# A change to a kernel

A Trainium2 kernel in Tile. Each change is traced through the code before it is run; then its result is given, and at the end why.

## The inputs

From the reference program:

~~~python
D_MODEL = 1024
BATCH = 1
SEQ = 256
DEPTH = 2
HEAD_DIM = 64
NA_HEADS = 8
NA_WIDTH = NA_HEADS * HEAD_DIM
GRID_W = 64
NA_KH_MAX = 8
NA_KW = 16
NA_QCOLS = 16
NA_KCOLS = NA_QCOLS + NA_KW
SW_HEADS = 8
SW_KV_HEADS = 2
SW_GROUP = SW_HEADS // SW_KV_HEADS
SW_WIDTH = SW_HEADS * HEAD_DIM
SW_KV_WIDTH = SW_KV_HEADS * HEAD_DIM
SW_WINDOW = 128
SW_BLOCK = 128
ROT_DIM = HEAD_DIM // 4
ROPE_THETA = 500000.0
OFF_QNA = NA_WIDTH
OFF_KNA = 2 * NA_WIDTH
OFF_VNA = 3 * NA_WIDTH
OFF_QSW = OFF_VNA + SW_WIDTH
OFF_KSW = OFF_QSW + SW_KV_WIDTH
OFF_VSW = OFF_KSW + SW_KV_WIDTH
N_BRANCHES = 2
PROJ_COLS = OFF_VSW + N_BRANCHES * D_MODEL
D_FF_DENSE = 2816
N_EXPERTS = 8
TOP_K = 2
D_FF_EXPERT = 3584
N_DENSE_LAYERS = (DEPTH + 1) // 2
N_MOE_LAYERS = DEPTH // 2
DEEPNORM_ALPHA = (2 * DEPTH) ** 0.25
DEEPNORM_BETA = (8 * DEPTH) ** -0.25
LN_EPS = 1e-5
NEG_INF = -1e30
kernel_name = "hybrid_natten_swa_moe_deepnorm"
~~~

The reference program's inputs, by name, type and shape:

~~~text
x: float32 [1, 256, 1024]
emb_ln_g: float32 [1024]
emb_ln_b: float32 [1024]
w_in: float32 [2, 1024, 4352]
b_gate: float32 [2, 2048]
na_rpb: float32 [2, 8, 15, 31]
sw_sink: float32 [2, 8]
w_branch_na: float32 [2, 512, 1024]
w_branch_sw: float32 [2, 512, 1024]
w_out: float32 [2, 1024, 1024]
ln1_g: float32 [2, 1024]
ln1_b: float32 [2, 1024]
ffn_w_gate: float32 [1, 1024, 2816]
ffn_w_up: float32 [1, 1024, 2816]
ffn_w_down: float32 [1, 2816, 1024]
moe_router: float32 [1, 1024, 8]
moe_w_gate: float32 [1, 8, 1024, 3584]
moe_w_up: float32 [1, 8, 1024, 3584]
moe_w_down: float32 [1, 8, 3584, 1024]
ln2_g: float32 [2, 1024]
ln2_b: float32 [2, 1024]
~~~

## The kernel

This version passes the check below. Parts that the changes do not touch are left out, as marked.

~~~python
import math
from contextlib import ExitStack
import numpy as np
import concourse.bass as bass
import concourse.tile as tile
from concourse import mybir
from concourse.bass import ds
from concourse._compat import with_exitstack
F32 = mybir.dt.float32
F32R = mybir.dt.float32r
BF16 = mybir.dt.bfloat16
I32 = mybir.dt.int32
AF = mybir.ActivationFunctionType
OP = mybir.AluOpType
AX = mybir.AxisListType
S, D, DEPTH = 256, 1024, 2
KC = D // 128
HD = 64
NH = 8
GRID_W, NA_KW = 64, 16
PROJ = 4352
FD, FE, NE = 2816, 3584, 8
ALPHA = (2 * DEPTH) ** 0.25
EPS = 1e-5
NEG = -1e30
RPB_R, RPB_C = 15, 31
TAB = 5 * RPB_C + 64
EARLY, LAST = (1, 5), 4
PE, ACT, DVE = (mybir.EngineType.PE, mybir.EngineType.Activation, mybir.EngineType.DVE)
SA, SB = 64, 32
SLOTS = SA + SB
C_COS, C_SIN, C_SWM, C_NAM, C_TRI, C_IOTA, C_LOW, C_ID, C_END = np.cumsum(
# ... lines 33 to 45 left out
    st = np.clip(qc - NA_KW // 2, 0, GRID_W - NA_KW)
# ... lines 47 to 54 left out
def tile_encoder(ctx: ExitStack, tc: tile.TileContext, x_in, emb_g, emb_b, w_in, b_gate, na_rpb, sw_sink,
# ... lines 56 to 59 left out
    cp = ctx.enter_context(tc.tile_pool(name="consts", bufs=1))
    wp = ctx.enter_context(tc.tile_pool(name="weights", bufs=4))
    xp = ctx.enter_context(tc.tile_pool(name="xres", bufs=1))
    bp = ctx.enter_context(tc.tile_pool(name="branches", bufs=1))
    rp = ctx.enter_context(tc.tile_pool(name="route", bufs=1))
    sp = ctx.enter_context(tc.tile_pool(name="small", bufs=4))
    pp = ctx.enter_context(tc.tile_pool(name="psum", bufs=4, space=bass.MemoryType.PSUM))
    def mm_bank():
        return pp.tile([128, 512], F32, tag="mm", name="mm")
    def acc_bank(i):
        return pp.tile([128, 512], F32, tag=f"a{i}", name=f"a{i}", bufs=1)
    flip = [0]
    part = [0]
    def part_tile(shape, name, step=1, dt=F32):
        k = (part[0] + 1) % 2
        part[0] += step
        return sp.tile(shape, dt, tag=f"part{k}", name=name, bufs=1)
    def tr_bank():
        flip[0] ^= 1
        return acc_bank(2 + flip[0])
    def y_bank():
        flip[0] ^= 1
        return acc_bank(flip[0])
    xt = xp.tile([128, 2, D], F32, name="x")
# ... lines 84 to 86 left out
    pcol = cp.tile([128, 96], F32, name="pcol")
    ident = cp.tile([128, 128], F32, name="ident")
# ... lines 89 to 91 left out
    cst = cp.tile([128, C_ID - C_TRI], F32, name="cst")
# ... lines 93 to 95 left out
    sinks = cp.tile([128, DEPTH, NH], F32, name="sinks")
    def late_loads():
        nc.sync.dma_start(cst, consts_in[:, C_TRI:C_ID])
        nc.sync.dma_start(sinks, sw_sink.rearrange("l h -> (l h)").partition_broadcast(128))
    ones = rp.tile([128, 128], BF16, name="ones")
    pool.memset(ones, 1.0)
    def warm(n):
        ps = mm_bank().rearrange("p (a b) -> p a b", a=4)
        for _ in range(n):
            pe.matmul(ps, ones, ones[:, None, :].to_broadcast([128, 4, 128]), start=True, stop=True)
    eps = cp.tile([128, 1], F32, name="eps")
    dve.memset(eps, EPS)
    hold = []
    def hold_back(n, a, v):
        hold[:] = [n, a.ins, v.ins]
# ... lines 111 to 115 left out
    only_extra = [None]
    def raw_tile(room=None, dt=F32):
        turn[0] += 1
        if room is None and rooms:
            p, tag, bufs = rooms[turn[0] % len(rooms)]
            return p.tile([128, 2048], dt, tag=tag, name="raw", **bufs)
        if room:
            return extra[0].tile([128, 2048], dt, tag="xraw", name="xraw")
        return wp.tile([128, 2048], dt, tag="raw", name="raw")
    def split_tile(name):
        nth[0] += 1
        if nth[0] // 2 % 4 == 3:
            return wp.tile([128, 2048], F32R, tag=name + "4", name=name, bufs=1)
        return wp.tile([128, 2048], F32R, tag=name, name=name, bufs=3)
    def load_w(src, a, b, loads=1, splits=1):
# ... lines 131 to 135 left out
        behind, after = hold and hold[0] <= 0, hold[1:]
# ... lines 137 to 153 left out
        return hi, lo
    def load_raw(src, a, b, loads=1):
        raw = raw_tile(only_extra[0])[:, :a * b].rearrange("p (a b) -> p a b", a=a)
        for i in range(0, a, a // loads):
            nc.sync.dma_start(raw[:, i:i + a // loads], src[:, i:i + a // loads])
        return raw
    def mm3(o, lh, ll, rh, rl, first, last):
        pe.matmul(o, lh, rh, start=first, stop=False)
        pe.matmul(o, lh, rl, start=False, stop=False)
        pe.matmul(o, ll, rh, start=False, stop=last)
    sq = []
    def ln_stats(v):
        st = sp.tile([128, 2, 6], F32, name="bnst")
        mv = sp.tile([128, 2], F32, name="bnmv")
        rs = sp.tile([128, 1], F32, name="bnrs")
        for i in range(2):
            dve.bn_stats(st[:, i], v[:, i * 512:(i + 1) * 512])
        dve.bn_aggr(mv, st)
        sq[:] = [act.activation(rs, mv[:, 1:2], AF.Sqrt, bias=eps)]
        return mv[:, 0:1], rs
    def ln_norm(v, stats):
        mean, rs = stats
        dve.reciprocal(rs, rs)
        return sq[0], dve.tensor_scalar(v, v, mean, rs, op0=OP.subtract, op1=OP.mult)
    def bcast(v, eng=pool):
        g = xp.tile([128, D], F32, tag="gb", name="gb", bufs=1)
        eng.dma_start(g, v.partition_broadcast(128))
        return g
    def ln_apply(x, g, bsrc, eng):
        for t in range(2):
            eng.tensor_mul(x[:, t], x[:, t], g)
        b = bcast(bsrc)
        for t in range(2):
            eng.tensor_add(x[:, t], x[:, t], b)
    def ln_col(ln, c):
        return pcol[:, ln * 16 + c:ln * 16 + c + 1], pcol[:, ln * 16 + 8 + c:ln * 16 + 9 + c]
    def new_xT():
        return (xp.tile([128, KC, S], F32R, tag="xTh", name="xTh"),
                xp.tile([128, KC, S], F32R, tag="xTl", name="xTl"))
    def to_xT(x, ln, t, hi, lo, full=None, mid=None):
        tk = slice(t * 128, (t + 1) * 128)
# ... lines 195 to 220 left out
    def finish(x, accs, t, free):
        for n in range(2):
            sl = x[:, t, n * 512:(n + 1) * 512]
            dve.scalar_tensor_tensor(sl, sl, ALPHA, accs[2 * t + n], op0=OP.mult, op1=OP.add)
        a, v = ln_norm(x[:, t], ln_stats(x[:, t]))
        if t:
            hold_back(free, a, v)
    def mixer(l, xh, xl, rest, x, mp, close_attention, early):
        ap = open_pool("att%d" % l, 1, "right")
        win = w_in[l].rearrange("(c p) n -> p c n", p=128)
        att = ap.tile([128, C_TRI], F32, name="att")
# ... lines 232 to 234 left out
        nam = att[:, C_NAM:C_TRI]
        def load_cols(c0, n):
            return [load_w(win[:, kh * 4:kh * 4 + 4, c0:c0 + n], 4, n) for kh in range(2)]
        def proj_x(ws, n, t, evict, between=None):
            ps = mm_bank()[:, :n]
            tk = slice(t * 128, (t + 1) * 128)
            with ExitStack() as es:
                for c in range(KC):
                    wh, wl = ws[c // 4]
                    if between and c == 2:
                        es.enter_context(tc.manual_schedule(engines={PE}))
                        between()
                    mm3(ps, xh[:, c, tk], xl[:, c, tk], wh[:, c % 4], wl[:, c % 4], c == 0, c == 7)
            return evict(t, ps)
        def proj_w(c0, evict):
            wh, wl = load_w(win[:, :, c0:c0 + 256], 8, 256)
            ps = mm_bank().rearrange("p (m s) -> p m s", m=2)
            for m in range(2):
                for c in range(KC):
                    cs = slice(m * 128, (m + 1) * 128)
                    mm3(ps[:, m], wh[:, c, cs], wl[:, c, cs], xh[:, c], xl[:, c], c == 0, c == 7)
            evict(ps)
        qksw = ap.tile([128, 2, 10, HD], F32, tag="qksw", name="qksw")
        vsw = ap.tile([128, 2, 2, HD], F32, name="vsw")
        vna = ap.tile([128, 2, NH, HD], F32, name="vna")
        qkT = ap.tile([128, 2, 4, S], F32, tag="qkT", name="qkT")
        qsT = ap.tile([128, 4, S], F32, name="qsT")
        ksT = ap.tile([128, 2, S], F32, name="ksT")
        gates = [mp.tile([128, 2, S], F32, tag="gm", name="gate", bufs=8) for _ in range(8)]
        def ev_kv(t, ps):
            act.activation(qksw[:, t, 8:10].rearrange("p h d -> p (h d)"), ps[:, :128], AF.Copy)
            return act.activation(vsw[:, t].rearrange("p h d -> p (h d)"), ps[:, 128:256], AF.Copy)
        def ev_q(t, ps):
            act.activation(qksw[:, t, 0:8].rearrange("p h d -> p (h d)"), ps, AF.Copy, scale=0.125)
        def ev_vna(t, ps):
            return act.activation(vna[:, t].rearrange("p h d -> p (h d)"), ps, AF.Copy)
# ... lines 271 to 295 left out
        rope = ap.tile([128, 3, 2, 10, 8], F32, tag="pt", name="rope", bufs=2)
# ... lines 297 to 303 left out
        kdup = ap.tile([128, 2, 2, 2, HD], F32, tag="pt", name="kdup", bufs=2)
# ... lines 305 to 314 left out
        def backward(v):
            return v.rearrange("p k (b s) -> p (k b) s", s=64)[:, :, ::-1]
        def scores(qT, kT, sc, add, sink):
# ... lines 318 to 324 left out
            nm = sp.tile([128, 4], F32, name="nm")
            sc4 = sc.rearrange("p i t s -> p (i t) s")
            den = sp.tile([128, 4], F32, name="den")
            rec = sp.tile([128, 4], F32, name="rec")
# ... lines 329 to 336 left out
            if sink is not None:
                es = sp.tile([128, 4], F32, name="es")
# ... lines 339 to 344 left out
        def attend(sc, v, yh, yl, rev=False):
            pts = []
            for i in range(2):
# ... lines 348 to 351 left out
                pt = ap.tile([128, 2, S], F32, tag="pt", name="pt", bufs=2)
# ... lines 353 to 357 left out
            def out():
                yb = y_bank()[:, :S]
                for kc in range(2):
                    for i in range(2):
                        pe.matmul(yb[i * 64:(i + 1) * 64], v(kc, i), pts[i][:, kc], start=kc == 0, stop=kc == 1)
                act.activation(yh, yb, AF.Copy)
                dve.tensor_sub(yl, yb, yh)
            return out
        sw = bp.tile([128, 2, 4, S], F32R, tag="br0", name="sw")
        na = bp.tile([128, 2, 4, S], F32R, tag="br1", name="na")
        swh, swl, nah, nal = sw[:, 0], sw[:, 1], na[:, 0], na[:, 1]
        def sw_scores(c):
            sc = ap.tile([128, 2, 2, S], F32, tag="sc", name="sc", bufs=3)
            scores(qsT[:, c], ksT[:, c // 2], sc, swm, sinks[:, l, 2 * c:2 * c + 2, None])
            return lambda: attend(sc, lambda kc, i: vsw[:, kc, c // 2], swh[:, c], swl[:, c])
        def na_table(h):
            tab = xp.tile([128, 4, TAB], F32, tag="gb", name="tab", bufs=1)
            for r in range(2):
                off = ((l * NH + h) * RPB_R + 5 - r) * RPB_C + 15 - 63
                pool.dma_start(tab[r * 64:(r + 1) * 64],
                               bass.AP(tensor=na_rpb.tensor, offset=na_rpb.offset + off,
                                       ap=[[1, 64], [RPB_R * RPB_C, 4], [1, TAB]]))
            return tab
        def na_bias(c, tab):
            if c:
                sc = ap.tile([128, 2, 2, S], F32, tag="sc", name="nb", bufs=3)
            else:
                sc = ap.tile([128, 2, 2, S], F32, tag="qksw", name="nb0")
            for qt in range(2):
                h = 2 * (c % 2)
                v = tab[:, h:h + 2, 62 * (1 - qt):62 * (1 - qt) + 157]
                v = bass.AP(tensor=v.tensor, offset=v.offset, ap=[v.ap[0], v.ap[1], [RPB_C, 4], [1, 64]])
                pool.tensor_add(sc[:, :, qt].rearrange("p i (k c) -> p i k c", k=4), v,
                                nam[:, None, None, :].to_broadcast([128, 2, 4, 64]))
            return sc
        def na_scores(c, sc):
            scores(qkT[:, 0, c], qkT[:, 1, c], sc, None, None)
            return lambda: attend(sc, lambda kc, i: vna[:, kc, 2 * c + i], nah[:, c], nal[:, c], True)
        def ev_qk(c):
            o = qkT[:, c // 2, 2 * (c % 2):2 * (c % 2) + 2]
            if c >= 2:
                return lambda ps: act.activation(o, ps, AF.Copy)
            return lambda ps: act.activation(o.rearrange("p k (b s) -> p (k b) s", s=64), backward(ps), AF.Copy,
                                             scale=0.125)
        def ev_gate(j):
            def ev(ps):
                for m in range(2):
                    b, g = divmod(2 * j + m, 8)
                    act.activation(gates[g][:, b], ps[:, m], AF.Identity,
                                   bias=pcol[:, 64 + l * 16 + 2 * j + m:65 + l * 16 + 2 * j + m])
            return ev
# ... lines 409 to 425 left out
        for n in range(2):
            ws = [load_w(wb[l].rearrange("(c p) n -> p c n", p=128)[:, :, n * 512:(n + 1) * 512], 4, 512)
                  for wb in (w_bna, w_bsw)]
            for mi in range(4):
# ... lines 430 to 439 left out
                mg = mp.tile([128, 2, S], F32R, tag="gm", name="merged", bufs=8)
# ... lines 441 to 446 left out
        def product(t, n, c):
            tk = slice(t * 128, (t + 1) * 128)
            wh, wl = wos[n][c // 4]
            mm3(accs[2 * t + n], merged[c][:, 0, tk], merged[c][:, 1, tk], wh[:, c % 4], wl[:, c % 4], c == 0, c == 7)
# ... lines 451 to 456 left out
        with tc.manual_schedule(engines={PE}):
# ... lines 458 to 466 left out
    def open_pool(name, bufs, side):
        es = ExitStack()
        p = es.enter_context(tc.tile_pool(name=name, bufs=bufs, side=side, reuse_waits="tile"))
        pools[name] = es
        return p
    def dense_ffn(x, xh, xl, rest, fp, early):
        wg = ffn_g[0].rearrange("(c p) n -> p c n", p=128)
        wu = ffn_u[0].rearrange("(c p) n -> p c n", p=128)
        wd = ffn_d[0].rearrange("(c p) n -> p c n", p=128)
        accs = [acc_bank(i) for i in range(4)]
        NJ = FD // 256
        def load_gu(j):
            return [load_w(w[:, :, j * 256:(j + 1) * 256], 8, 256) for w in (wg, wu)]
        def new_h():
            return (fp.tile([128, 2, S], F32R, name="hh", bufs=4), fp.tile([128, 2, S], F32R, name="hl", bufs=4))
        def first():
# ... lines 483 to 486 left out
            for t in range(2):
# ... lines 488 to 496 left out
                h = fp.tile([128, S], F32, name="h", bufs=3)
# ... lines 498 to 510 left out
        def gate_up(j):
            ws = load_gu(j)
            hh, hl = new_h()
            for m in range(2):
                cs = slice(m * 128, (m + 1) * 128)
                ps = mm_bank().rearrange("p (b s) -> p b s", b=2)
                for b, (wh, wl) in enumerate(ws):
                    for c in range(KC):
                        mm3(ps[:, b], wh[:, c, cs], wl[:, c, cs], xh[:, c], xl[:, c], c == 0, c == 7)
                h = fp.tile([128, S], F32, name="h", bufs=3)
                act.activation(h, ps[:, 0], AF.Silu)
                dve.tensor_mul(h, h, ps[:, 1])
                act.activation(hh[:, m], h, AF.Copy)
                dve.tensor_sub(hl[:, m], h, hh[:, m])
            return hh, hl
        def load_d(j):
            return load_w(wd[:, 2 * j:2 * j + 2], 2, 1024)
        def down(j, t, h, d):
            tk = slice(t * 128, (t + 1) * 128)
            (hh, hl), (dh, dl) = h, d
            for n in range(2):
                ns = slice(n * 512, (n + 1) * 512)
                for m in range(2):
                    mm3(accs[2 * t + n], hh[:, m, tk], hl[:, m, tk], dh[:, m, ns], dl[:, m, ns],
                        j == 0 and m == 0, j == NJ - 1 and m == 1)
        steps = first()
        hs = [next(steps)]
# ... lines 538 to 559 left out
    def early(ln):
        nxt[:] = new_xT()
        yield to_xT(xt, ln, 0, *nxt)
    def rest(ln, g, b):
        def part():
            out = to_xT(xt, ln, 1, *xT)
            if ln == 0:
                return lambda: ln_apply(xt, bcast(g, nc.sync), b, pool)
            hold_back(0, *out)
            ln_apply(xt, bcast(g), b, pool)
            return out[0]
        return part
    ln_norm(xt[:, 0], ln_stats(xt[:, 0]))
    nxt[:] = new_xT()
    with tc.manual_schedule(engines={PE, ACT, DVE}):
# ... lines 575 to 579 left out
    with tc.tile_pool(name="mix0", bufs=1) as mp:
        mixer(0, *xT, rest(0, emb_g, emb_b), xt, mp, lambda ap: pools["att0"].close(), early(1))
    xT = list(nxt)
    with tc.tile_pool(name="ffn0", bufs=1) as fp:
# ... lines 584 to 586 left out
    def prefetch_room(ap):
        pools["att1"].close()
        extra.append(open_pool("wextra", 7, "right"))
        ctx.push(pools["wextra"])
        rt["wr"] = wr = xp.tile([128, KC, 32], F32, tag="gb", name="wr", bufs=1)
        pool.memset(wr, 0.0)
        pool.dma_start(wr[:, :, 0:NE], router[0].rearrange("(c p) e -> p c e", p=128))
    trib = rp.tile([128, 128], BF16, name="trib")
    pool.tensor_copy(trib, tri)
    lg = rp.tile([128, 2, NE], F32, name="lg")
    rank = rp.tile([128, 2, NE], F32, name="rank")
    Ab = rp.tile([128, 2, NE], BF16, name="Ab")
    A = rp.tile([128, 2, NE], F32, name="A")
    pos = rp.tile([128, 2, NE], F32, name="pos")
    cnt_f = rp.tile([128, NE], F32, name="cnt_f")
    def route(t):
        tk = slice(t * 128, (t + 1) * 128)
        if not t:
            rt["xth"] = bp.tile([128, 2, D], F32R, tag="br0", name="xth")
            rt["xtl"] = bp.tile([128, 2, D], F32R, tag="br1", name="xtl")
            rt["xfull"] = xp.tile([128, KC, S], F32, tag="xTh", name="xfull")
# ... lines 608 to 613 left out
        ps = mm_bank()
# ... lines 615 to 620 left out
        ps = mm_bank()[:, :128]
# ... lines 622 to 625 left out
        this = lg[:, t, :, None].to_broadcast([128, NE, NE])
        other = lg[:, t, None, :].to_broadcast([128, NE, NE])
        dve.tensor_tensor(eq, other, this, op=OP.is_equal)
        dve.tensor_tensor(gt, other, this, op=OP.is_gt)
# ... lines 630 to 635 left out
        ps = mm_bank()
# ... lines 637 to 647 left out
    with tc.tile_pool(name="mix1", bufs=1, reuse_waits="tile") as mp:
        mixer(1, *xT, rest(2, ln2_g[0], ln2_b[0]), xt, mp, prefetch_room, routed)
    ep = ctx.enter_context(tc.tile_pool(name="moe", bufs=1, reuse_waits="tile"))
    xth, xtl = rt["xth"], rt["xtl"]
    def route_weights():
        oh = [ep.tile([128, 2, NE], F32, name=f"oh{i}") for i in range(2)]
        v = [ep.tile([128, 2], F32, name=f"v{i}") for i in range(2)]
        tmp = ep.tile([128, 2, NE], F32, name="rt_tmp")
        for i in range(2):
            dve.tensor_scalar(oh[i], rank, float(i), None, op0=OP.is_equal)
            dve.tensor_mul(tmp, oh[i], lg)
            dve.reduce_sum(v[i], tmp, axis=AX.X)
        w1 = ep.tile([128, 2], F32, name="w1")
        e2 = v[1]
        dve.tensor_sub(e2, v[1], v[0])
        act.activation(e2, e2, AF.Exp)
        dve.tensor_scalar(w1, e2, 1.0, None, op0=OP.add)
        dve.reciprocal(w1, w1)
        dve.tensor_mul(e2, e2, w1)
        comb = ep.tile([128, 2, NE], F32, name="comb")
        dve.tensor_mul(comb, oh[0], w1[:, :, None].to_broadcast([128, 2, NE]))
        dve.tensor_mul(tmp, oh[1], e2[:, :, None].to_broadcast([128, 2, NE]))
        dve.tensor_add(comb, comb, tmp)
        return comb
    FIXED = 2
    RANK_AT = [3, 0, 4, 1, 2, 5]
    WIDE = [True] * FIXED + [r < 3 for r in RANK_AT]
    def take_turns(comb):
        n, own = NE - FIXED, slice(FIXED, NE)
        who = ep.tile([128, n], I32, name="who")
        cap, left = (ep.tile([128, NE], F32, name=v) for v in ("cap", "left"))
        cmax = ep.tile([128, 1], F32, name="cmax")
        cmi = ep.tile([128, 1], I32, name="cmi")
        c = cnt_f[:, own]
        this, other = c[:, :, None].to_broadcast([128, n, n]), c[:, None, :].to_broadcast([128, n, n])
        g, q = (ep.tile([128, n, n], F32, name="turn%d" % i) for i in range(2))
        dve.tensor_tensor(q, other, this, op=OP.is_equal)
        dve.tensor_tensor(g, other, this, op=OP.is_gt)
        dve.tensor_tensor(q, q, low[:, own, own], op=OP.mult)
        dve.tensor_add(g, g, q)
        rk = ep.tile([128, n], F32, name="turn_rk")
        dve.tensor_reduce(rk, g, axis=AX.X, op=OP.add)
        for i, r in enumerate(RANK_AT):
            dve.tensor_scalar(g[:, i], rk, float(r), None, op0=OP.is_equal)
        res = []
        for k, v in enumerate((pos, comb)):
            o = ep.tile([128, 2, NE], F32, name="turn_v%d" % k)
            dve.tensor_copy(o[:, :, 0:FIXED], v[:, :, 0:FIXED])
            for t in range(2):
                dve.tensor_mul(q, g, v[:, t, None, own].to_broadcast([128, n, n]))
                dve.tensor_reduce(o[:, t, own], q, axis=AX.X, op=OP.add)
            res.append(o)
        dve.tensor_mul(q, g, iota[:, None, FIXED - 1:NE - 1].to_broadcast([128, n, n]))
        at = ep.tile([128, n], F32, name="turn_at")
        dve.tensor_reduce(at, q, axis=AX.X, op=OP.add)
        dve.tensor_copy(who, at)
        dve.memset(cap, float(SLOTS))
        dve.tensor_scalar(cap[:, own], rk, sum(WIDE) - FIXED - 0.5, float(SB), op0=OP.is_lt, op1=OP.mult)
        dve.tensor_scalar(cap[:, own], cap[:, own], float(SA), None, op0=OP.add)
        dve.tensor_sub(left, cnt_f, cap)
        dve.reduce_max(cmax, left, axis=AX.X)
        dve.tensor_scalar(cmi, cmax, float(SLOTS), None, op0=OP.add)
        return res[0], res[1], who, cap, cmi
    def gather(S_sel, n, bank=lambda c2: mm_bank()):
        gx = xp.tile([128, KC, 256], F32, tag="xTh", name="gx")[:, :, :n]
        pss = {}
        def token_tile(c2, t):
            if not t:
                pss[c2] = bank(c2).rearrange("p (c s) -> p c s", c=2)[:, :, :n]
            for i in range(2):
                c = 2 * c2 + i
                for k, src in enumerate((xth, xtl)):
                    pe.matmul(pss[c2][:, i], src[:, t, c * 128:(c + 1) * 128], S_sel[:, t], start=i + k + t == 0,
                              stop=i + k + t == 3)
        def out(c2):
            g, b = ln_col(3, 2 * c2)
            act.activation(gx[:, 2 * c2], pss[c2][:, 0], AF.Identity, bias=b, scale=g)
            g, b = ln_col(3, 2 * c2 + 1)
            dve.tensor_scalar(gx[:, 2 * c2 + 1], pss[c2][:, 1], g, b, op0=OP.mult, op1=OP.add)
        def step(c2):
            for t in range(2):
                token_tile(c2, t)
            out(c2)
        return gx, [lambda c2=c2: step(c2) for c2 in range(KC // 2)], (token_tile, out)
    def select(S_sel, sl, pcols, ts=(0, 1)):
        for t in ts:
            dve.tensor_scalar(S_sel[:, t, sl], iota, pcols(t), None, op0=OP.is_equal)
    SLICES = [(0, 1024), (1024, 1024), (2048, 1024), (3072, 512)]
    LASTJ = len(SLICES) - 1
    pack = {}
    def new_pack():
        pk = xp.tile([128, 2, 256], F32, tag="gb", name="pack", bufs=1)
        pool.tensor_copy(pk[:, 1, 0:128].rearrange("p (a s) -> p a s", a=2),
                         iota[:, None, 0:SA].to_broadcast([128, 2, SA]))
        pool.tensor_copy(pk[:, 1, 128:256].rearrange("p (a s) -> p a s", a=4),
                         iota[:, None, SA:SLOTS].to_broadcast([128, 4, SB]))
        pack["hbT"], pack["rows"] = pk[:, 0], pk[:, 1]
    def expert_start(pcols, wide=True):
        S2 = part_tile([128, 2, 256], "S2", dt=F32R)
        na = 1 + wide
        for t in range(2):
            dve.tensor_scalar(S2[:, t, 0:128 * na], pack["rows"][:, 0:128 * na], pcols(t), None, op0=OP.is_equal)
        ps = mm_bank().rearrange("p (a s) -> p a s", a=2)
        for a in range(na):
            for t in range(2):
                pe.transpose(ps[:, a, t * 128:(t + 1) * 128], S2[:, t, a * 128:(a + 1) * 128].bitcast(F32), ident)
        ST = ep.tile([128, 2, S], F32R, name="ST")
        dve.tensor_copy(ST[:, 0:na], ps[:, 0:na])
        return ST
    def gate_up(wg, wu, gx, j, between=None, wide=True):
        c0, W = SLICES[j]
        nk, H = 2048 // W, W // 2
        A, B = [], mm_bank() if wide else None
        for b, w in enumerate((wg, wu)):
            A.append(mm_bank())
            if wide:
                outB = B[:, b * 256:b * 256 + W // 4].rearrange("p (m f) -> p m f", f=128)
            for kk in range(KC // nk):
                wt = load_raw(w[:, kk * nk:(kk + 1) * nk, c0:c0 + W], nk, W)
                wq = wt.rearrange("p k (h m s f) -> p k h s m f", h=2, s=2, f=128)
                for k in range(nk):
                    c = kk * nk + k
                    first, last = c == 0, c == KC - 1
                    for i in range(4):
                        pe.matmul(A[b][i * 32:i * 32 + 32, 0:H], gx[:, c, i % 2 * 32:i % 2 * 32 + 32],
                                  wt[:, k, i // 2 * H:i // 2 * H + H], start=first, stop=last)
                    for i in range(4 if wide else 0):
                        pe.matmul(outB[i * 32:i * 32 + 32], gx[:, c, SA:SLOTS], wq[:, k, i // 2, i % 2],
                                  start=first, stop=last)
            if b == 0 and between:
                between()
        ha = part_tile([128, 512], "eh")[:, 0:H]
        act.activation(ha, A[0][:, 0:H], AF.Silu)
        dve.tensor_mul(ha, ha, A[1][:, 0:H])
        if not wide:
            return ha,
        hb = ep.tile([128, 256], F32, name="hb")[:, 0:W // 4]
        act.activation(hb, B[:, 0:W // 4], AF.Silu)
        dve.tensor_mul(hb, hb, B[:, 256:256 + W // 4])
        return ha, hb
    def h_turn(h, tiles=None):
        if tiles is None:
            tiles = ep.tile([128, 512], F32, name="haT"), pack["hbT"]
        out = []
        for i, v in enumerate(h):
            n = v.shape[1]
            ps = mm_bank()[:, 0:n]
            for m in range(n // 128):
                pe.transpose(ps[:, m * 128:(m + 1) * 128], v[:, m * 128:(m + 1) * 128], ident)
            hT = tiles[i][:, 0:n]
            if i:
                dve.tensor_copy(hT, ps)
            else:
                act.activation(hT, ps, AF.Copy)
            out.append(hT)
        return out
    def downA(hT, yA, m, wt, ns, first, last):
        for i in range(4):
            pe.matmul(yA[i * 32:i * 32 + 32], hT[0][:, m * 128 + i * 32:m * 128 + i * 32 + 32], wt[i // 2][:, ns],
                      start=first, stop=last)
    def downB(hT, yB, m, wt, ns, first, last):
        for i in range(4):
            pe.matmul(yB[i * 32:i * 32 + 32], hT[1][:, m * 128 + i * 32:m * 128 + i * 32 + 32], wt[i][:, ns],
                      start=first, stop=last)
    def down(wd, hT, yb, j, between=()):
        between = list(between)
        c0, W = SLICES[j]
        k0, nh = c0 // 128, W // 256
        tiles = []
        NS = [slice(0, 512), slice(512, 1024)]
        for m in range(nh):
            wt = load_raw(wd[:, k0 + m:k0 + m + nh + 1:nh], 2, 1024)
            tiles.append([wt[:, i] for i in range(2)])
            for n in range(2):
                downA(hT, yb[n], m, tiles[m], NS[n], j == 0 and m == 0, j == LASTJ and m == nh - 1)
            if m % 2:
                quarters = [tiles[m - 1][0], tiles[m][0], tiles[m - 1][1], tiles[m][1]]
                for n in range(len(yb) - 2):
                    downB(hT, yb[2 + n], m // 2, quarters, NS[n], j == 0 and m == 1, j == LASTJ and m == nh - 1)
            if between:
                between.pop(0)()
    def expert_out(yb, n, ys):
        y = raw_tile(only_extra[0], F32R).rearrange("p (a f) -> p a f", a=4)
        for a in range(len(yb) // 2):
            act.activation(y[:, 2 * a], yb[2 * a + n], AF.Copy)
            dve.tensor_sub(y[:, 2 * a + 1], yb[2 * a + n], y[:, 2 * a])
        ys.append(y[:, 0:len(yb)])
    def scatter(ST, ys, ccols, t, n):
        ns = slice(n * 512, (n + 1) * 512)
        tk = slice(t * 128, (t + 1) * 128)
        ps = mm_bank()
        k = ys[n].shape[1]
        for i in range(k):
            pe.matmul(ps, ST[:, i // 2, tk], ys[n][:, i], start=i == 0, stop=i == k - 1)
        dve.scalar_tensor_tensor(xt[:, t, ns], ps, ccols(t), xt[:, t, ns], op0=OP.mult, op1=OP.add)
    def expert_end(ST, ys, ccols):
        for n in range(2):
            for t in range(2):
                scatter(ST, ys, ccols, t, n)
    st = rp.tile([128, 2, 2, 6], F32, name="out_st")
    mv = rp.tile([128, 2, 2], F32, name="out_mv")
    sd = rp.tile([128, 2], F32, name="out_sd")
    nm = rp.tile([128, 1], F32, name="out_nm")
    def out_part(n):
        for t in range(2):
            dve.bn_stats(st[:, t, n], xt[:, t, n * 512:(n + 1) * 512])
    def out_stats():
        for t in range(2):
            dve.bn_aggr(mv[:, t], st[:, t])
        act.activation(sd, mv[:, :, 1], AF.Sqrt, bias=eps)
        dve.reciprocal(sd, sd)
        dve.scalar_tensor_tensor(nm, mv[:, 1, 0:1], -1.0, sd[:, 1:2], op0=OP.mult, op1=OP.mult)
    def last_down(wd, hT, yb, ST, ccols):
        k0 = SLICES[LASTJ][0] // 128
        ys = []
        for n in range(2):
            dw = load_raw(wd[:, k0:k0 + 4, n * 512:(n + 1) * 512], 4, 512, 1 + n)
            w = [dw[:, i] for i in range(4)]
            for m in range(2):
                downA(hT, yb[n], m, (w[m], w[2 + m]), slice(None), False, m == 1)
                if n and m == 0:
                    for t in range(2):
                        scatter(ST, ys, ccols, t, 0)
            if len(yb) > 2:
                downB(hT, yb[2 + n], 0, w, slice(None), False, True)
            expert_out(yb, n, ys)
        out_part(0)
        for t in range(2):
            scatter(ST, ys, ccols, t, 1)
            dve.bn_stats(st[:, t, 1], xt[:, t, 512:])
    mgv = moe_g[0].rearrange("e (c p) n -> p e c n", p=128)
    muv = moe_u[0].rearrange("e (c p) n -> p e c n", p=128)
    mdv = moe_d[0].rearrange("e (c p) n -> p e c n", p=128)
    turns = []
    def pair_select(Sp, pi, ts=(0, 1)):
        for i in range(2):
            e = 2 * pi + i
            src = turns[0] if turns else pos
            select(Sp, slice(i * 128, (i + 1) * 128), lambda t: src[:, t, e:e + 1], ts)
    def pair_start(pi):
        Sp = ep.tile([128, 2, 256], F32R, name="Sp")
        pair_select(Sp, pi)
        gx, steps, _ = gather(Sp, 256)
        return Sp, gx, steps
# ... lines 892 to 894 left out
    Sp = ep.tile([128, 2, 256], F32R, name="Sp")
    gx, _, (gather_tile, gather_out) = gather(Sp, 256, acc_bank)
    with tc.manual_schedule(engines={PE}):
        steps = route(1)
# ... lines 899 to 914 left out
    pair = Sp, gx, None
# ... lines 916 to 919 left out
    late = None
    ends = []
    for e in range(NE):
        Sp, gx, _ = pair
        hs = slice(e % 2 * 128, e % 2 * 128 + 128)
        wide = WIDE[e]
        if e < FIXED:
            wg, wu, wd = (w[:, e] for w in (mgv, muv, mdv))
        else:
            it = nc.values_load(turns[2][0:1, e - FIXED:e - FIXED + 1], engines=[mybir.EngineType.SP], min_val=0, max_val=NE - 1,
                                skip_runtime_bounds_check_because="a sum with one term, the index of an expert")
            wg, wu, wd = (w[:, ds(it, 1)].rearrange("p e c n -> p (e c) n") for w in (mgv, muv, mdv))
        for j in range(LASTJ + 1):
            final = e == NE - 1 and j == LASTJ
            held = []
            def turn_late(held=held, late=late, final=final):
                if late:
                    held.append(late[0]())
            with ExitStack() as es:
                if e == j == 0:
                    es.enter_context(tc.manual_schedule(engines={PE}))
                h = gate_up(wg, wu, gx[:, :, hs], j, turn_late, wide)
# ... lines 942 to 950 left out
            if final:
                last_t = ep.tile([128, 512], F32, tag="Sp", name="hT")
                pair = []
                steps = [lambda: None, lambda: pair.append(h_turn(h, (last_t[:, 0:256], last_t[:, 256:384])))]
            if late:
                late[1](held[0], steps)
            if j == 1:
                ST = expert_start(lambda t: turns[0][:, t, e:e + 1], wide)
            if j == 0:
                yb = [acc_bank(n) for n in range(4 if wide else 2)]
            def late_down(hT, between, e=e, j=j, wd=wd, ST=ST if j else None, yb=yb, final=final):
                ccols = lambda t: turns[1][:, t, e:e + 1]
                if final:
                    return last_down(wd, pair[0], yb, ST, ccols)
                down(wd, hT, yb, j, between)
                if j == LASTJ:
                    ys = []
                    for n in range(2):
                        expert_out(yb, n, ys)
                    ends.append(lambda: expert_end(ST, ys, ccols))
            late = (lambda h=h: h_turn(h)), late_down
    with tc.manual_schedule(engines={PE}):
        late[1](None, [])
    out_stats()
# ... lines 975 to 978 left out
    _, _, _, cap, cmi = turns
    cnt = nc.values_load(cmi[0:1, 0:1], min_val=0, max_val=S)
    with tc.If(cnt > SLOTS):
        only_extra[0] = True
# ... lines 983 to 985 left out
        with tc.For_i(0, -(-(S - SA) // SLOTS), 1):
            dve.tensor_scalar(pos, pos, -float(SLOTS), None, op0=OP.add)
            with tc.For_i(0, NE, 1) as e:
                pe_col = ep.tile([128, 2, 1], F32, name="pe_col")
                ce_col = ep.tile([128, 2, 1], F32, name="ce_col")
                dve.tensor_copy(pe_col, pos[:, :, ds(e, 1)])
                dve.tensor_copy(ce_col, comb[:, :, ds(e, 1)])
                Sp = ep.tile([128, 2, 256], F32R, name="Sp")
# ... lines 994 to 997 left out
                wg, wu, wd = (w[:, ds(e, 1)].rearrange("p e c n -> p (e c) n") for w in (mgv, muv, mdv))
                ST = expert_start(lambda t: pe_col[:, t])
                yb = [acc_bank(n) for n in range(4)]
                for j in range(LASTJ + 1):
                    hT = h_turn(gate_up(wg, wu, gx, j))
                    down(wd, hT, yb, j)
                ys = []
                for n in range(2):
                    expert_out(yb, n, ys)
                expert_end(ST, ys, lambda t: ce_col[:, t])
        for n in range(2):
            out_part(n)
        out_stats()
    ov = out[0].rearrange("(t p) d -> p t d", p=128)
    with tc.manual_schedule(engines={ACT, DVE}):
# ... lines 1013 to 1024 left out
_INS = ["x", "emb_ln_g", "emb_ln_b", "w_in", "b_gate", "na_rpb", "sw_sink", "w_branch_na", "w_branch_sw", "w_out",
        "ln1_g", "ln1_b", "ffn_w_gate", "ffn_w_up", "ffn_w_down", "moe_router", "moe_w_gate", "moe_w_up",
        "moe_w_down", "ln2_g", "ln2_b"]
_OUTS = [((1, S, D), "float32")]
def kernel(**inputs):
# ... lines 1030 to 1042 left out
    for name in _INS + ["pcol", "consts"]:
        a = laid[name] if name in laid else _np.ascontiguousarray(inputs[name])
        arrays[f"in_{name}_dram"] = a
        args.append(nc.dram_tensor(f"in_{name}_dram", a.shape, _mybir.dt.from_np(a.dtype), kind="ExternalInput").ap())
    for i, (shape, dtype) in enumerate(_OUTS):
        dt = _mybir.dt.from_np(_np.dtype(dtype))
        args.append(nc.dram_tensor(f"out_{i}_dram", shape, dt, kind="ExternalOutput").ap())
# ... lines 1050 to 1054 left out
~~~

## The check

Each version is built for the chip and then run in the instruction-level simulator with its race detector on. The run must end, and the outputs must be finite and agree with the reference within bounds. A version can fail by a data race, a semaphore race, a deadlock, NaN or inf, wrong values, a read of memory that it has not written, or a refusal by the build. The simulator fills memory that was never written with NaN and refuses most reads of bytes that still belong to an earlier tile. Tile gives a tile its slot at its first write; tiles of one tag take their slots in the order in which the code first writes them, while other ready work may be reordered; a deadlock over slots is found when the kernel is built. The race detector takes semaphore waits and drains, with what follows from them, as order. Queue order serves between TensorE's matmuls and transposes, except in the row-tile case below; on another engine it does not order a compute instruction's write after an earlier compute instruction's read, whatever the distance. It also counts as data races, when nothing orders them, two engines on one PSUM bank and 32-partition quadrant, reads included; two matmuls from different row tiles of one tiling mode into one bank and quadrant; and two Pool instructions in which different Q7 cores both read or both write the same 16 partitions, the cores being counted from each operand's start partition. A wait on an engine's compute instruction covers its earlier compute instructions. Most reads of SBUF or PSUM bytes last written under another tensor's name are refused, padding included.

## Change 1, to the kernel above

~~~diff
--- before.py
+++ after.py
@@ -26,7 +26,7 @@
 RPB_R, RPB_C = 15, 31
 TAB = 5 * RPB_C + 64
 EARLY, LAST = (1, 5), 4
-PE, ACT, DVE = (mybir.EngineType.PE, mybir.EngineType.Activation, mybir.EngineType.DVE)
+PE, ACT, DVE, SP = (mybir.EngineType.PE, mybir.EngineType.Activation, mybir.EngineType.DVE, mybir.EngineType.SP)
 SA, SB = 64, 32
 SLOTS = SA + SB
 C_COS, C_SIN, C_SWM, C_NAM, C_TRI, C_IOTA, C_LOW, C_ID, C_END = np.cumsum(
@@ -736,148 +736,119 @@
     LASTJ = len(SLICES) - 1
     pack = {}
     def new_pack():
-        pk = xp.tile([128, 2, 256], F32, tag="gb", name="pack", bufs=1)
-        pool.tensor_copy(pk[:, 1, 0:128].rearrange("p (a s) -> p a s", a=2),
+        pk = xp.tile([128, 256], F32, tag="gb", name="pack", bufs=1)
+        pool.tensor_copy(pk[:, 0:128].rearrange("p (a s) -> p a s", a=2),
                          iota[:, None, 0:SA].to_broadcast([128, 2, SA]))
-        pool.tensor_copy(pk[:, 1, 128:256].rearrange("p (a s) -> p a s", a=4),
+        pool.tensor_copy(pk[:, 128:256].rearrange("p (a s) -> p a s", a=4),
                          iota[:, None, SA:SLOTS].to_broadcast([128, 4, SB]))
-        pack["hbT"], pack["rows"] = pk[:, 0], pk[:, 1]
+        pack["rows"] = pk
     def expert_start(pcols, wide=True):
-        S2 = part_tile([128, 2, 256], "S2", dt=F32R)
+        S2 = part_tile([128, 2, 256], "S2")
         na = 1 + wide
         for t in range(2):
             dve.tensor_scalar(S2[:, t, 0:128 * na], pack["rows"][:, 0:128 * na], pcols(t), None, op0=OP.is_equal)
-        ps = mm_bank().rearrange("p (a s) -> p a s", a=2)
+        ps = tr_bank().rearrange("p (a s) -> p a s", a=2)
         for a in range(na):
             for t in range(2):
-                pe.transpose(ps[:, a, t * 128:(t + 1) * 128], S2[:, t, a * 128:(a + 1) * 128].bitcast(F32), ident)
-        ST = ep.tile([128, 2, S], F32R, name="ST")
+                pe.transpose(ps[:, a, t * 128:(t + 1) * 128], S2[:, t, a * 128:(a + 1) * 128], ident)
+        ST = ep.tile([128, 2, S], F32, name="ST")
         dve.tensor_copy(ST[:, 0:na], ps[:, 0:na])
         return ST
-    def gate_up(wg, wu, gx, j, between=None, wide=True):
+    def gate_up(wg, wu, gx, j, wide=True):
         c0, W = SLICES[j]
-        nk, H = 2048 // W, W // 2
+        nk, Q = 2048 // W, W // 4
         A, B = [], mm_bank() if wide else None
         for b, w in enumerate((wg, wu)):
             A.append(mm_bank())
-            if wide:
-                outB = B[:, b * 256:b * 256 + W // 4].rearrange("p (m f) -> p m f", f=128)
+            sets = [A[b][:, 0:Q], A[b][:, Q:2 * Q]] + ([B[:, b * 256:b * 256 + Q]] if wide else [])
             for kk in range(KC // nk):
                 wt = load_raw(w[:, kk * nk:(kk + 1) * nk, c0:c0 + W], nk, W)
-                wq = wt.rearrange("p k (h m s f) -> p k h s m f", h=2, s=2, f=128)
                 for k in range(nk):
                     c = kk * nk + k
-                    first, last = c == 0, c == KC - 1
-                    for i in range(4):
-                        pe.matmul(A[b][i * 32:i * 32 + 32, 0:H], gx[:, c, i % 2 * 32:i % 2 * 32 + 32],
-                                  wt[:, k, i // 2 * H:i // 2 * H + H], start=first, stop=last)
-                    for i in range(4 if wide else 0):
-                        pe.matmul(outB[i * 32:i * 32 + 32], gx[:, c, SA:SLOTS], wq[:, k, i // 2, i % 2],
-                                  start=first, stop=last)
-            if b == 0 and between:
-                between()
-        ha = part_tile([128, 512], "eh")[:, 0:H]
-        act.activation(ha, A[0][:, 0:H], AF.Silu)
-        dve.tensor_mul(ha, ha, A[1][:, 0:H])
-        if not wide:
-            return ha,
-        hb = ep.tile([128, 256], F32, name="hb")[:, 0:W // 4]
-        act.activation(hb, B[:, 0:W // 4], AF.Silu)
-        dve.tensor_mul(hb, hb, B[:, 256:256 + W // 4])
-        return ha, hb
-    def h_turn(h, tiles=None):
-        if tiles is None:
-            tiles = ep.tile([128, 512], F32, name="haT"), pack["hbT"]
+                    for s, out in enumerate(sets):
+                        for q in range(4):
+                            pe.matmul(out[q * 32:q * 32 + 32], gx[:, c, s * 32:s * 32 + 32],
+                                      wt[:, k, q * Q:(q + 1) * Q], start=c == 0 and s != 1, stop=c == KC - 1 and s != 0)
+        n = 3 if wide else 2
+        h = part_tile([128, 512], "eh")[:, 0:2 * Q]
+        act.activation(h, A[0][:, 0:2 * Q], AF.Silu)
+        dve.tensor_mul(h, h, A[1][:, 0:2 * Q])
+        parts = [(h, 2)]
+        if wide:
+            hb = ep.tile([128, 256], F32, name="hb")[:, 0:Q]
+            act.activation(hb, B[:, 0:Q], AF.Silu)
+            dve.tensor_mul(hb, hb, B[:, 256:256 + Q])
+            parts.append((hb, 1))
+        return parts
+    def h_turn(parts):
+        hT = ep.tile([128, 768], F32, name="hT", bufs=2)
         out = []
-        for i, v in enumerate(h):
-            n = v.shape[1]
-            ps = mm_bank()[:, 0:n]
-            for m in range(n // 128):
-                pe.transpose(ps[:, m * 128:(m + 1) * 128], v[:, m * 128:(m + 1) * 128], ident)
-            hT = tiles[i][:, 0:n]
-            if i:
-                dve.tensor_copy(hT, ps)
-            else:
-                act.activation(hT, ps, AF.Copy)
-            out.append(hT)
+        at = 0
+        for v, n in parts:
+            N = v.shape[1]
+            nb = N // n // 32
+            dve.transpose(hT[:, at:at + N], v.rearrange("p (s f b) -> p s b f", s=n, f=32))
+            out += [hT[:, at + i * 32 * nb:at + (i + 1) * 32 * nb].rearrange("p (b s) -> p b s", b=nb)
+                    for i in range(n)]
+            at += N
         return out
-    def downA(hT, yA, m, wt, ns, first, last):
-        for i in range(4):
-            pe.matmul(yA[i * 32:i * 32 + 32], hT[0][:, m * 128 + i * 32:m * 128 + i * 32 + 32], wt[i // 2][:, ns],
-                      start=first, stop=last)
-    def downB(hT, yB, m, wt, ns, first, last):
-        for i in range(4):
-            pe.matmul(yB[i * 32:i * 32 + 32], hT[1][:, m * 128 + i * 32:m * 128 + i * 32 + 32], wt[i][:, ns],
-                      start=first, stop=last)
-    def down(wd, hT, yb, j, between=()):
+    def down(wd, hT, yb, j, between=(), final=False):
         between = list(between)
         c0, W = SLICES[j]
-        k0, nh = c0 // 128, W // 256
-        tiles = []
-        NS = [slice(0, 512), slice(512, 1024)]
-        for m in range(nh):
-            wt = load_raw(wd[:, k0 + m:k0 + m + nh + 1:nh], 2, 1024)
-            tiles.append([wt[:, i] for i in range(2)])
+        nb = W // 128
+        for m in range(nb):
+            if m % 2 == 0:
+                wt = load_raw(wd[:, c0:c0 + W].rearrange("e (p b) n -> p (e b) n", b=nb)[:, m:m + 2], 2, 1024,
+                              1 + (final and m + 2 == nb))
+            w = wt[:, m % 2]
+            first, last = j == m == 0, j == LASTJ and m == nb - 1
             for n in range(2):
-                downA(hT, yb[n], m, tiles[m], NS[n], j == 0 and m == 0, j == LASTJ and m == nh - 1)
-            if m % 2:
-                quarters = [tiles[m - 1][0], tiles[m][0], tiles[m - 1][1], tiles[m][1]]
-                for n in range(len(yb) - 2):
-                    downB(hT, yb[2 + n], m // 2, quarters, NS[n], j == 0 and m == 1, j == LASTJ and m == nh - 1)
-            if between:
+                for s in range(2):
+                    r = n * 64 + s * 32
+                    pe.matmul(yb[0][r:r + 32], hT[s][:, m], w[:, n * 512:(n + 1) * 512], start=first, stop=last)
+            if len(yb) > 1:
+                for n in range(2 * (m % 2)):
+                    for i in range(2):
+                        r = n * 64 + i * 32
+                        pe.matmul(yb[1][r:r + 32], hT[2][:, m - 1 + i], wt[:, i, n * 512:(n + 1) * 512],
+                                  start=j == 0 and m == 1, stop=last)
+            if between and m % 2:
                 between.pop(0)()
-    def expert_out(yb, n, ys):
-        y = raw_tile(only_extra[0], F32R).rearrange("p (a f) -> p a f", a=4)
-        for a in range(len(yb) // 2):
-            act.activation(y[:, 2 * a], yb[2 * a + n], AF.Copy)
-            dve.tensor_sub(y[:, 2 * a + 1], yb[2 * a + n], y[:, 2 * a])
-        ys.append(y[:, 0:len(yb)])
-    def scatter(ST, ys, ccols, t, n):
-        ns = slice(n * 512, (n + 1) * 512)
+    def expert_out(yb):
+        y = ep.tile([128, 2, 512], F32, name="y")
+        act.activation(y[:, 0], yb[0], AF.Copy)
+        if len(yb) > 1:
+            dve.tensor_copy(y[:, 1], yb[1])
+        return y[:, 0:len(yb)]
+    def scatter(ST, y, ccols, t):
         tk = slice(t * 128, (t + 1) * 128)
-        ps = mm_bank()
-        k = ys[n].shape[1]
-        for i in range(k):
-            pe.matmul(ps, ST[:, i // 2, tk], ys[n][:, i], start=i == 0, stop=i == k - 1)
-        dve.scalar_tensor_tensor(xt[:, t, ns], ps, ccols(t), xt[:, t, ns], op0=OP.mult, op1=OP.add)
-    def expert_end(ST, ys, ccols):
+        pss = [tr_bank() for _ in range(2)]
+        k = y.shape[1]
+        for a in range(k):
+            for n in range(2):
+                r = slice(n * 64, n * 64 + 64)
+                pe.matmul(pss[n], ST[r, a, tk], y[r, a], start=a == 0, stop=a == k - 1)
         for n in range(2):
-            for t in range(2):
-                scatter(ST, ys, ccols, t, n)
+            ns = slice(n * 512, (n + 1) * 512)
+            dve.scalar_tensor_tensor(xt[:, t, ns], pss[n], ccols(t), xt[:, t, ns], op0=OP.mult, op1=OP.add)
+    def expert_end(ST, y, ccols):
+        for t in range(2):
+            scatter(ST, y, ccols, t)
     st = rp.tile([128, 2, 2, 6], F32, name="out_st")
     mv = rp.tile([128, 2, 2], F32, name="out_mv")
     sd = rp.tile([128, 2], F32, name="out_sd")
     nm = rp.tile([128, 1], F32, name="out_nm")
-    def out_part(n):
-        for t in range(2):
+    def out_part(t):
+        for n in range(2):
             dve.bn_stats(st[:, t, n], xt[:, t, n * 512:(n + 1) * 512])
-    def out_stats():
-        for t in range(2):
-            dve.bn_aggr(mv[:, t], st[:, t])
-        act.activation(sd, mv[:, :, 1], AF.Sqrt, bias=eps)
-        dve.reciprocal(sd, sd)
-        dve.scalar_tensor_tensor(nm, mv[:, 1, 0:1], -1.0, sd[:, 1:2], op0=OP.mult, op1=OP.mult)
-    def last_down(wd, hT, yb, ST, ccols):
-        k0 = SLICES[LASTJ][0] // 128
-        ys = []
-        for n in range(2):
-            dw = load_raw(wd[:, k0:k0 + 4, n * 512:(n + 1) * 512], 4, 512, 1 + n)
-            w = [dw[:, i] for i in range(4)]
-            for m in range(2):
-                downA(hT, yb[n], m, (w[m], w[2 + m]), slice(None), False, m == 1)
-                if n and m == 0:
-                    for t in range(2):
-                        scatter(ST, ys, ccols, t, 0)
-            if len(yb) > 2:
-                downB(hT, yb[2 + n], 0, w, slice(None), False, True)
-            expert_out(yb, n, ys)
-        out_part(0)
-        for t in range(2):
-            scatter(ST, ys, ccols, t, 1)
-            dve.bn_stats(st[:, t, 1], xt[:, t, 512:])
+    def out_stats(t):
+        dve.bn_aggr(mv[:, t], st[:, t])
+        act.activation(sd[:, t:t + 1], mv[:, t, 1:2], AF.Sqrt, bias=eps)
+        dve.reciprocal(sd[:, t:t + 1], sd[:, t:t + 1])
+        if t:
+            dve.scalar_tensor_tensor(nm, mv[:, 1, 0:1], -1.0, sd[:, 1:2], op0=OP.mult, op1=OP.mult)
     mgv = moe_g[0].rearrange("e (c p) n -> p e c n", p=128)
     muv = moe_u[0].rearrange("e (c p) n -> p e c n", p=128)
-    mdv = moe_d[0].rearrange("e (c p) n -> p e c n", p=128)
     turns = []
     def pair_select(Sp, pi, ts=(0, 1)):
         for i in range(2):
@@ -924,21 +895,19 @@
         hs = slice(e % 2 * 128, e % 2 * 128 + 128)
         wide = WIDE[e]
         if e < FIXED:
-            wg, wu, wd = (w[:, e] for w in (mgv, muv, mdv))
+            wg, wu, wd = mgv[:, e], muv[:, e], moe_d[0, e:e + 1]
         else:
-            it = nc.values_load(turns[2][0:1, e - FIXED:e - FIXED + 1], engines=[mybir.EngineType.SP], min_val=0, max_val=NE - 1,
+            it = nc.values_load(turns[2][0:1, e - FIXED:e - FIXED + 1], engines=[SP], min_val=0, max_val=NE - 1,
                                 skip_runtime_bounds_check_because="a sum with one term, the index of an expert")
-            wg, wu, wd = (w[:, ds(it, 1)].rearrange("p e c n -> p (e c) n") for w in (mgv, muv, mdv))
+            wg, wu = (w[:, ds(it, 1)].rearrange("p e c n -> p (e c) n") for w in (mgv, muv))
+            wd = moe_d[0, ds(it, 1)]
         for j in range(LASTJ + 1):
             final = e == NE - 1 and j == LASTJ
-            held = []
-            def turn_late(held=held, late=late, final=final):
-                if late:
-                    held.append(late[0]())
             with ExitStack() as es:
                 if e == j == 0:
                     es.enter_context(tc.manual_schedule(engines={PE}))
-                h = gate_up(wg, wu, gx[:, :, hs], j, turn_late, wide)
+                h = gate_up(wg, wu, gx[:, :, hs], j, wide)
+            hT = h_turn(h)
             if e == 0 and j == 1:
                 comb = route_weights()
                 turns += take_turns(comb)
@@ -949,29 +918,26 @@
             if j == 1 and ends:
                 ends.pop()()
             if final:
-                last_t = ep.tile([128, 512], F32, tag="Sp", name="hT")
-                pair = []
-                steps = [lambda: None, lambda: pair.append(h_turn(h, (last_t[:, 0:256], last_t[:, 256:384])))]
+                act.activation(sd[:, 0:1], eps, AF.Sqrt)
             if late:
-                late[1](held[0], steps)
+                late(steps)
             if j == 1:
                 ST = expert_start(lambda t: turns[0][:, t, e:e + 1], wide)
             if j == 0:
-                yb = [acc_bank(n) for n in range(4 if wide else 2)]
-            def late_down(hT, between, e=e, j=j, wd=wd, ST=ST if j else None, yb=yb, final=final):
+                yb = [acc_bank(n) for n in range(1 + wide)]
+            def late(between, e=e, j=j, hT=hT, wd=wd, ST=ST if j else None, yb=yb, final=final):
                 ccols = lambda t: turns[1][:, t, e:e + 1]
-                if final:
-                    return last_down(wd, pair[0], yb, ST, ccols)
-                down(wd, hT, yb, j, between)
+                down(wd, hT, yb, j, between, final)
                 if j == LASTJ:
-                    ys = []
-                    for n in range(2):
-                        expert_out(yb, n, ys)
-                    ends.append(lambda: expert_end(ST, ys, ccols))
-            late = (lambda h=h: h_turn(h)), late_down
+                    y = expert_out(yb)
+                    if not final:
+                        return ends.append(lambda: expert_end(ST, y, ccols))
+                    for t in range(2):
+                        scatter(ST, y, ccols, t)
+                        out_part(t)
+                        out_stats(t)
     with tc.manual_schedule(engines={PE}):
-        late[1](None, [])
-    out_stats()
+        late(())
     gbf = raw_tile(False)
     gf, bf = gbf[:, :D], gbf[:, D:]
     pool.dma_start(gf, ln2_g[1].partition_broadcast(128))
@@ -995,19 +961,16 @@
                 gx, steps, _ = gather(Sp[:, :, 0:128], 128)
                 for step in steps:
                     step()
-                wg, wu, wd = (w[:, ds(e, 1)].rearrange("p e c n -> p (e c) n") for w in (mgv, muv, mdv))
+                wg, wu = (w[:, ds(e, 1)].rearrange("p e c n -> p (e c) n") for w in (mgv, muv))
+                wd = moe_d[0, ds(e, 1)]
                 ST = expert_start(lambda t: pe_col[:, t])
-                yb = [acc_bank(n) for n in range(4)]
+                yb = [acc_bank(n) for n in range(2)]
                 for j in range(LASTJ + 1):
-                    hT = h_turn(gate_up(wg, wu, gx, j))
-                    down(wd, hT, yb, j)
-                ys = []
-                for n in range(2):
-                    expert_out(yb, n, ys)
-                expert_end(ST, ys, lambda t: ce_col[:, t])
-        for n in range(2):
-            out_part(n)
-        out_stats()
+                    down(wd, h_turn(gate_up(wg, wu, gx, j)), yb, j)
+                expert_end(ST, expert_out(yb), lambda t: ce_col[:, t])
+        for t in range(2):
+            out_part(t)
+            out_stats(t)
     ov = out[0].rearrange("(t p) d -> p t d", p=128)
     with tc.manual_schedule(engines={ACT, DVE}):
         for t, n in ((1, 1), (0, 0), (0, 1), (1, 0)):
~~~

### Trace

1. Hunks in order.
- `SP` is added as a name.
- `new_pack` shrinks to [128,256], tag `gb`; `hbT` goes.
- `expert_start`: `S2` and `ST` become F32; `ps` comes from `tr_bank` (a2/a3).
- `gate_up`: three slot sets times four column quarters; new start/stop flags; tags `mm`, `part`, `hb`.
- `h_turn`: `dve.transpose` into `hT` [128,768], bufs=2.
- `down`: new row layout of `wd`; `yb` is a0 and a1 only.
- `expert_out`: `y` [128,2,512] F32 in `ep`.
- `scatter`: K=64 matmuls into two `tr_bank` tiles.
- Stats go per token tile; `last_down` and `mdv` go.
- Main loop: `hT = h_turn(h)` at once, `late` is one function, an extra Sqrt into `sd[:, 0:1]`.
- Overflow loop adapted.

2. `gate_up` flags. W=1024 gives Q=256, nk=2; W=512 gives Q=128, nk=4. At c=0, set 0 writes `A[b][q*32:.., 0:Q]` with start. Set 1 writes `Q:2Q` without start (`s != 1`). Does set 1 add onto stale data? The Trainium skill, "PSUM — Partial Sum Buffer", states that a first matmul clears the bits of the whole bank in the quadrants it writes, and that a later group in disjoint columns then overwrites. Set 0 has cleared each quadrant q just before, so set 1 overwrites at c=0, and both accumulate for c=1..7. In `B`, b=1's start clears the bits over b=0's columns, but b=0 ended at c=7 and its data stays. Output: partition q*32+slot, column s*Q+f', feature q*Q+f'. The four outputs are column tiles on separate quadrants, N=256 at most.

3. `h_turn`. For `h`, N=2Q=512, n=2, nb=8. The view `p (s f b) -> p s b f` with f=32 puts column s*Q+f*nb+b at position (s,b,f). The Trainium skill, "VectorE: DVE Perf Modes", says the DVE transposes 32×32 blocks only. That gives hT[q*32+f, (s,b,slot)] = feature q*Q+f*nb+b = (q*32+f)*nb+b = p*nb+b. For `hb`, N=256, n=1, nb=8, at=512, ending at column 768, the tile width. At j=3: nb=4, columns 0:256 and 256:384. Both operands are fp32 SBUF starting at partition 0, with three free dims on the input. Whether the builder takes a strided input here, the Trainium skill does not say.

4. `down` layout. `nb = W // 128` is 8 or 4, equal to step 3. `e (p b) n -> p (e b) n` gives row c0+p*nb+b, which matches p*nb+b. `wt` holds b=m,m+1, and `w = wt[:, m % 2]` pairs with `hT[s][:, m]`. `yb[0]` rows n*64+s*32 hold slot s*32+i for output half n; four quadrants each start at j=m=0. `yb[1]` runs at odd m only (`range(2 * (m % 2))`): row n*64+i*32 sums block m-1+i with `wt[:, i]`, so even and odd blocks sit in separate quadrants, started at j=0, m=1. The last trip j=3, m=3 stops both. `loads` is 2 only for final m=2, where a//loads=1 is valid.

5. `between`. Before, one pop per m for nh=4 or 2. Now one per odd m: 4 for W=1024, 2 for W=512. The counts agree. The lines that set `steps` (942 to 950) are partly left out. The final `late(())` pops nothing.

6. `scatter` values. `rows` 0:128 is iota[0:64] twice; 128:256 is iota[64:96] four times. For a=0, half n, partitions n*64..+64 map to slots 0..63, matching `y[r, 0]`. For a=1 both 32-row groups map to slots 64..95, so the contraction adds the even and odd partial sums of step 4. For a narrow expert k=1, and only `ST[:, 0]`, `y[:, 0]` are written and read. All 128 partitions of a0/a1 are written before `expert_out` copies them.

7. Row tiles in `scatter`. n=0 uses rows 0..63, n=1 rows 64..127. Do two row tiles write one bank? `pss = [tr_bank() for _ in range(2)]` flips each call, giving a3 and a2 or the reverse, so within a call each row tile has its own bank. Across t the flip has moved twice, so n keeps its bank. Across experts `expert_start` flips once, so the banks swap row tiles. Each is then a new tile of a bufs=1 tag, whose first write waits for the release after the DVE `scalar_tensor_tensor` read. That read waited on the earlier matmul, which orders the pair by semaphore. `y_bank` shares `flip` only in the mixer.

8. a2/a3 lifetimes. The first `gather(Sp, 256, acc_bank)` uses a0..a3 and frees them in `gather_out` before e=0. Afterwards `yb` takes `range(1 + wide)`, so a2/a3 carry only short tiles: transposes then `tensor_copy`, or scatter then add. No tile there waits on a later one.

9. Slots of `hT`, bufs=2. hT(j) is written at step j, then `late` runs down(j-1), which reads hT(j-1). hT(j+1) takes the slot of hT(j-1), whose readers were already issued. Two live tiles suffice. At e=0, j=0 the manual block holds `gate_up` alone.

10. `y`, `ST`, `yb`, one slot each. Expert e: `ST` written at j=1. At e+1, j=0, `late` runs down(e,3), and `expert_out` writes `y`; the new `yb` is first written at j=1. At e+1, j=1, `ends.pop()()` scatters with ST(e) and y(e) before `expert_start` writes ST(e+1). y(e+1) follows a full expert later. `part` tiles: `h` is now consumed by `h_turn` at once, so `S2` finds its slot released. `mm` holds three tiles in `gate_up` plus gather steps, within four.

11. Final block under `manual_schedule(engines={PE})`. PE order: down(7,3), scatter t=0, scatter t=1. Scatter t=1 needs a2/a3 released by DVE reads of t=0, which depend only on earlier PE work. No cycle forms. e=7 has RANK_AT[5]=5, narrow, k=1. `act.activation(sd[:, 0:1], eps, AF.Sqrt)` reads the memset `eps`; `out_stats(0)` overwrites that column before `reciprocal` reads it. `nm` is written at t=1 after `sd[:, 1:2]`.

12. Space and precision. In `ep`: `hT` 6144 B replaces `haT` 2048 B, `y` adds 4096 B, net 8192 B per partition; `gb` stays sized by `gb` at 4096 B. The total cannot be formed because lines are left out, `rooms` among them; the earlier placing of `hbT` inside `pack` suggests little slack. All new matmul operands are plain F32 on both sides, so the hi/lo split is not needed. `moe_d[0, ds(it, 1)]` sliced and rearranged merges a size-1 dim with b; the register lives on SP, which issues `load_raw`.

13. Overflow loop. `gate_up(wg, wu, gx, j)` defaults to wide, `yb` has two banks, and the arguments match the new signatures.

14. Weighing. Indices, flags and slot orders close on printed lines. Open risks, in order met: a build refusal for the 8 KiB growth or the strided `dve.transpose` input, neither shown. The riskiest new access is the two row tiles in `scatter`, closed by `pss = [tr_bank() for _ in range(2)]`. The forecast is a pass.

Verdict before the run: it passes the check (chance of passing: 62 in 100).

### Result

The version passed the check. It also gave the right result on a Trainium2 chip.

## Why change 1 passed

A near version failed with a data race:

~~~text
PsumBankConflict: PSUM bank conflict (core 0): PE WRITE(a2_7324) and the earlier PE WRITE(a2_7324) both use PSUM bank 5, partitions 0-31, and nothing orders them: the earlier instruction is PE instruction #5203 and engine PE is only synchronized with PE instructions through #5008. PSUM collision: two Tensor Engine matmuls from different row tiles (stationary operands at SBUF partitions 0 and 32, tiling mode 32x128) write the same PSUM bank quadrant (partitions 0-127 and 0-127) without ordering. The PE array runs different row tiles of one tiling mode concurrently; on trn2 this is NRT error 1004 (PSUM_COLLISION) at 4 or more fp32 columns per matmul and silently wrong sums at 1-2 columns.
[cut]
~~~

From that version to this one:

~~~diff
--- before.py
+++ after.py
@@ -808,26 +808,25 @@
                     pe.matmul(yb[0][r:r + 32], hT[s][:, m], w[:, n * 512:(n + 1) * 512], start=first, stop=last)
             if len(yb) > 1:
-                for q in range(4):
-                    pe.matmul(yb[1][q * 32:q * 32 + 32, 0:256], hT[2][:, m], w[:, q * 256:(q + 1) * 256],
-                              start=first, stop=last)
+                for n in range(2 * (m % 2)):
+                    for i in range(2):
+                        r = n * 64 + i * 32
+                        pe.matmul(yb[1][r:r + 32], hT[2][:, m - 1 + i], wt[:, i, n * 512:(n + 1) * 512],
+                                  start=j == 0 and m == 1, stop=last)
             if between and m % 2:
                 between.pop(0)()
     def expert_out(yb):
-        y = ep.tile([128, 768], F32, name="y")
-        act.activation(y[:, 0:512], yb[0], AF.Copy)
+        y = ep.tile([128, 2, 512], F32, name="y")
+        act.activation(y[:, 0], yb[0], AF.Copy)
         if len(yb) > 1:
-            dve.tensor_copy(y[:, 512:768], yb[1][:, 0:256])
-        return y[:, 0:512 + 256 * (len(yb) - 1)]
+            dve.tensor_copy(y[:, 1], yb[1])
+        return y[:, 0:len(yb)]
     def scatter(ST, y, ccols, t):
         tk = slice(t * 128, (t + 1) * 128)
-        wide = y.shape[1] > 512
         pss = [tr_bank() for _ in range(2)]
-        for n in range(2):
-            r = slice(n * 64, n * 64 + 64)
-            pe.matmul(pss[n], ST[r, 0, tk], y[r, 0:512], start=True, stop=not wide)
-        for q in range(4 if wide else 0):
-            r = slice(q * 32, q * 32 + 32)
-            pe.matmul(pss[q // 2][:, q % 2 * 256:q % 2 * 256 + 256], ST[r, 1, tk], y[r, 512:768], start=False,
-                      stop=q % 2 == 1)
+        k = y.shape[1]
+        for a in range(k):
+            for n in range(2):
+                r = slice(n * 64, n * 64 + 64)
+                pe.matmul(pss[n], ST[r, a, tk], y[r, a], start=a == 0, stop=a == k - 1)
         for n in range(2):
             ns = slice(n * 512, (n + 1) * 512)
~~~

The rule comes from the Trainium skill, "PSUM — Partial Sum Buffer", and the message agrees: matmuls from different row tiles of one tiling mode must not write one bank and quadrant unordered. TensorE queue order does not cover that pair.

The exposed place is `scatter`. Here `r = slice(n * 64, n * 64 + 64)` and the target `pss[n]` share the index n, and `pss = [tr_bank() for _ in range(2)]` yields two different banks. Each bank therefore sees one row tile, for a=0 and a=1 alike.

The near version used `r = slice(q * 32, q * 32 + 32)` with target `pss[q // 2]`. Then q=0 and q=1, stationary operands at partitions 0 and 32, both wrote `pss[0]`, in columns 0:256 and 256:512. That fits the message: `a2_7324` twice, tiling mode 32x128, the earlier write #5203, PE synchronized only through #5008. Disjoint columns of one bank do not separate them. The near version on a chip: not run.

The new `down` makes the 64-row form possible. `yb[1][r:r + 32]` with `r = n * 64 + i * 32` puts half n on partitions n*64 to n*64+63, even and odd blocks apart. `rows` holds `iota[:, None, SA:SLOTS]` four times, so the 64-row contraction adds both partial sums.

The trace in hindsight. The forecast was right. Step 7 decided it by asking "Do two row tiles write one bank?" and closing on the two `tr_bank` tiles; steps 4 and 6 supplied the layout that lets a=1 use the same rows as a=0.

Step 5 rested on the left-out lines that set `steps`, step 8 on the left-out calls of `gather_out`, and step 12 left the space total unformed. The result settles the open doubts: the 8192 B growth fits (6144 − 2048 + 4096), and the build takes the strided `dve.transpose` input of step 3. The chip run gave the right result as well.

To carry over. When a change gives TensorE matmuls stationary operands of fewer than 128 partitions at different start partitions, list the PSUM bank that each row tile writes. Two row tiles of one tiling mode must not write one bank and quadrant without a wait or an explicit drain between them, even when their columns are disjoint; separate banks avoid it.
